# A change to a kernel

A Trainium2 kernel in Tile. Each change is traced through the code before it is run; then its result is given, and at the end why.

## The inputs

From the reference program:

~~~python
D_MODEL = 2048
BATCH = 1
SEQ = 256
DEPTH = 1
D_MIX = D_MODEL
ATTN_WIDTH = D_MIX // 2
SSM_WIDTH = D_MIX - ATTN_WIDTH
DIFF_HEAD_DIM = 64
N_DIFF_HEADS = ATTN_WIDTH // (2 * DIFF_HEAD_DIM)
SSM_GROUP = 16
N_SSM_GROUPS = SSM_WIDTH // SSM_GROUP
SSM_STATE = 64
D_FF = ((8 * D_MODEL) // 3 + 255) // 256 * 256
Q_BLOCK = 128
DT_MIN = 1e-3
DT_MAX = 1e-1
LN_EPS = 1e-5
RMS_EPS = 1e-5
DEEPNORM_ALPHA = (2 * DEPTH) ** 0.25
DEEPNORM_BETA = (8 * DEPTH) ** -0.25
FFN_RES_WEIGHT = 0.5
N_SUBLAYERS = 3
IN_COLS = 3 * ATTN_WIDTH + SSM_WIDTH
kernel_name = 'hymba_style_diffattn_s5_macaron_deepnorm_adaln'
~~~

The reference program's inputs, by name, type and shape:

~~~text
x: float32 [1, 256, 2048]
c: float32 [1, 2048]
w_cond: float32 [1, 2048, 18432]
b_cond: float32 [1, 18432]
ffn1_w1: float32 [1, 2048, 5632]
ffn1_w3: float32 [1, 2048, 5632]
ffn1_w2: float32 [1, 5632, 2048]
w_in: float32 [1, 2048, 4096]
lambda_q1: float32 [1, 64]
lambda_k1: float32 [1, 64]
lambda_q2: float32 [1, 64]
lambda_k2: float32 [1, 64]
subln_g: float32 [1, 128]
ssm_a_re: float32 [1, 64, 64]
ssm_a_im: float32 [1, 64, 64]
ssm_log_dt: float32 [1, 64]
ssm_b_re: float32 [1, 64, 64, 16]
ssm_b_im: float32 [1, 64, 64, 16]
ssm_c_re: float32 [1, 64, 16, 64]
ssm_c_im: float32 [1, 64, 16, 64]
ssm_d: float32 [1, 1024]
glu_w: float32 [1, 1024, 1024]
glu_b: float32 [1, 1024]
w_out: float32 [1, 2048, 2048]
ffn2_w1: float32 [1, 2048, 5632]
ffn2_w3: float32 [1, 2048, 5632]
ffn2_w2: float32 [1, 5632, 2048]
ln_g: float32 [1, 3, 2048]
ln_b: float32 [1, 3, 2048]
~~~

## The kernel

This version passes the check below. Parts that the changes do not touch are left out, as marked.

~~~python
import math
from contextlib import ExitStack
import numpy as np
import concourse.bass as bass
import concourse.tile as tile
from concourse import mybir
from concourse.masks import make_identity
F32 = mybir.dt.float32
F32R = mybir.dt.float32r
I32 = mybir.dt.int32
AF = mybir.ActivationFunctionType
ALU = mybir.AluOpType
AX = mybir.AxisListType
D = 2048
T = 256
F = 5632
NK = D // 128
NF = F // 128
ALPHA = 2.0 ** 0.25
EPS = 1e-5
LAMBDA_INIT = 0.8 - 0.6 * math.exp(0.0)
PIECES = ((0, 16), (16, 16), (32, 12))
NH = 8
NG = 32
NSLAB = 14
GVB = 4
CH = 1024
RAW = 6
AHEAD = 4
NKO = 6
PEQ = 0
R_F1 = 2.5
MAGIC = 12582912.0
NEG = -1.0e30
class Later:
    def __init__(self, engine):
        self.engine, self.ops = engine, []
    def __getattr__(self, name):
        def call(out, *a, **k):
            n = 1
            for d in out.shape[1:]:
                n *= d
            self.ops.append((0.07 + n / 960.0, lambda: getattr(self.engine, name)(out, *a, **k)))
        return call
    def take(self):
        ops, self.ops = self.ops, []
        return ops
class Job:
    def __init__(self, mm, src, post=None):
        self.mm, self.src = mm, src
        self.pre, self.post = [], [post] if post else []
def tile_layer(tc, A, out):
    nc = tc.nc
    V, S, PE, SP, GP = nc.vector, nc.scalar, nc.tensor, nc.sync, nc.gpsimd
    with ExitStack() as ctx:
        sb = ctx.enter_context(tc.tile_pool(name="sb", bufs=1))
        ring = ctx.enter_context(tc.tile_pool(name="ring", bufs=2))
        tmp = ctx.enter_context(tc.tile_pool(name="tmp", bufs=2))
        dram = ctx.enter_context(tc.tile_pool(name="dram", bufs=1, space=bass.MemoryType.DRAM))
        psp = ctx.enter_context(tc.tile_pool(name="psp", bufs=8, space=bass.MemoryType.PSUM))
        ctx.enter_context(tc.manual_schedule())
        def psum():
            return psp.tile([128, 512], F32, tag="ps", name="ps")
        def slab(name, dt=F32):
            return sb.tile([128, D], dt, tag="slab", name=name, bufs=NSLAB)
        def small(shape, name, bufs=2, dt=F32, tag=None):
            return tmp.tile(shape, dt, tag=tag or name, name=name, bufs=bufs)
        def w1(shape, name):
            return small(shape, name, 4, tag="w1")
        def w2(shape, name):
            return small(shape, name, 3, tag="w2")
        def cells(t):
            n = [0]
            def take(name=None, w=NG, dt=F32):
                n[0] += 1
                v = t[:, (n[0] - 1) * NG:(n[0] - 1) * NG + w]
                return v.bitcast(dt) if dt != F32 else v
            return take
        ident = sb.tile([128, 128], F32, tag="ident", name="ident")
        make_identity(nc, ident)
        ones = sb.tile([128, 128], F32, tag="ones", name="ones")
        V.memset(ones, 1.0)
        mask = sb.tile([128, 384], F32, tag="mask", name="mask")
        GP.memset(mask, 0.0)
        for c0 in (0, 256):
            GP.affine_select(out=mask[:, c0:c0 + 128], in_=mask[:, c0:c0 + 128], compare_op=ALU.is_ge, fill=NEG,
                             base=0, pattern=[[-1, 128]], channel_multiplier=1)
        shapes = dict(cT=(NK,), bcT=(9, NK), lngT=(3, NK), lnbT=(3, NK), s5a=(3, NG), s5d=(8,), glub=(8,), sublng=(1,))
        sizes = {k: int(np.prod(v)) for k, v in shapes.items()}
        cst = sb.tile([128, sum(sizes.values())], F32, tag="cst", name="cst")
        SP.dma_start(cst, A["cst"])
        view, o = {}, 0
        for k, v in shapes.items():
            x = cst[:, o:o + sizes[k]]
            view[k] = x.rearrange("p (a b) -> p a b", a=v[0]) if len(v) == 2 else x
            o += sizes[k]
        cT, bcT, lngT, lnbT, s5a, s5d, glub, sublng = (view[k] for k in shapes)
        lamv = w1([128, 4, 64], "lamv")
        SP.dma_start(lamv, A["lamv"].rearrange("(o a) b -> o a b", o=1).to_broadcast([128, 4, 64]))
        sc = sb.tile([128, NK], F32, tag="sc", name="sc")
        S.activation(sc, cT, AF.Silu)
        modT = sb.tile([128, 9, NK], F32, tag="modT", name="modT")
        lam = sb.tile([128, 1], F32, tag="lam", name="lam")
        growD = dram.tile([2, D], F32, tag="growD", name="growD")
        scrA = dram.tile([8, 128, 1536], F32, tag="scrA", name="scrA")
        scrB = dram.tile([8, 128, D], F32, tag="scrB", name="scrB")
        KD = dram.tile([8, 128, 128], F32, tag="KD", name="KD")
        sD = dram.tile([1024, 4, 64], F32, tag="sD", name="sD")
        yD = dram.tile([1024, 4, 64], F32, tag="yD", name="yD")
        st = {"rate": 1.0, "credit": 0.0}
        gv_tiles, gv_order = {}, []
        bg = []
        def drain(budget=None):
            st["credit"] = 1e9 if budget is None else min(st["credit"], budget) + budget
            while bg and st["credit"] > 0.0:
                cost, f = bg.pop(0)
                f()
                st["credit"] -= cost
            if budget is None:
                st["credit"] = 0.0
        def gv_load(n):
            if n < len(gv_order) and n not in gv_tiles:
                blk, kt, h = gv_order[n]
                t = st["gv"].tile([128, 1024], F32, tag="gv", name="gv", bufs=GVB)
                SP.dma_start(t, A["w_cond"][kt * 128:(kt + 1) * 128, blk * D + h * 1024:blk * D + (h + 1) * 1024])
                gv_tiles[n] = t
        def gv_step(n):
            def go():
                for i in range(GVB):
                    gv_load(n + i)
                t = gv_tiles.pop(n)
                blk, kt, h = gv_order[n]
                if kt == 0 and h == 0:
                    st["acc"] = slab("acc")
                a = st["acc"][:, h * 1024:(h + 1) * 1024]
                if kt == 0:
                    V.tensor_scalar(a, t, sc[:, 0:1], None, op0=ALU.mult)
                else:
                    V.scalar_tensor_tensor(out=a, in0=t, scalar=sc[:, kt:kt + 1], in1=a, op0=ALU.mult, op1=ALU.add)
                gv_load(n + GVB)
            return go
        phase = ExitStack()
        ctx.enter_context(phase)
        def open_phase(name):
            phase.close()
            st["gv"] = phase.enter_context(tc.tile_pool(name=name, bufs=2))
        def mod_cols(blk, p):
            V.tensor_tensor(modT[:, blk, :], p[:, 0:NK], bcT[:, blk, :], op=ALU.add)
            if blk % 3 == 1:
                V.tensor_scalar(modT[:, blk, :], modT[:, blk, :], 1.0, None, op0=ALU.add)
        def gv_cols(blk):
            def go():
                p = psum()
                for j in range(NK):
                    PE.matmul(p[:, j:j + 1], st["acc"][:, j * 128:(j + 1) * 128], ones[:, 0:1], start=True, stop=True)
                mod_cols(blk, p)
            return go
        def gv_rows(blk):
            sub = blk // 3
            w = 1.0 if sub == 1 else 0.5
            def go():
                g = slab("G")
                for q in range(4):
                    p = psum()
                    cs = slice(q * 512, (q + 1) * 512)
                    PE.matmul(p, ones, st["acc"][:, cs], start=True, stop=False)
                    brow = w2([1, 512], "brow")
                    SP.dma_start(brow, A["bg"][sub:sub + 1, cs])
                    PE.matmul(p, ones[0:1, :], brow, start=False, stop=True)
                    V.tensor_scalar(g[:, cs], p, 1.0, w, op0=ALU.add, op1=ALU.mult)
                if sub == 1:
                    GP.dma_start(growD[0:1, :], g[0:1, :])
                else:
                    st["G"] = g
            return go
        def add_block(blk):
            for kt in range(NK):
                for h in range(2):
                    gv_order.append((blk, kt, h))
                    bg.append((1.2, gv_step(len(gv_order) - 1)))
            bg.append((4.0, lambda: None))
            bg.append((0.5, gv_rows(blk) if blk % 3 == 2 else gv_cols(blk)))
        def vexp(V, o, x, take, n=NG):
            xc, k, r, p, q = (take(w=n) for _ in range(5))
            V.tensor_scalar(xc, x, 89.0, -104.0, op0=ALU.min, op1=ALU.max)
            V.tensor_scalar(k, xc, 1.4426950408889634, MAGIC, op0=ALU.mult, op1=ALU.add)
            V.tensor_scalar(k, k, MAGIC, None, op0=ALU.subtract)
            V.scalar_tensor_tensor(r, in0=k, scalar=-0.693359375, in1=xc, op0=ALU.mult, op1=ALU.add)
            V.scalar_tensor_tensor(r, in0=k, scalar=2.12194440e-4, in1=r, op0=ALU.mult, op1=ALU.add)
            V.tensor_scalar(p, r, 1.0 / 5040.0, None, op0=ALU.mult)
            for c in (720.0, 120.0, 24.0, 6.0, 2.0, 1.0):
                V.scalar_tensor_tensor(p, in0=p, scalar=1.0 / c, in1=r, op0=ALU.add, op1=ALU.mult)
            V.tensor_scalar(k, k, 128.0, -127.0, op0=ALU.min, op1=ALU.max)
            V.tensor_scalar(q, k, 127.0, 8388608.0, op0=ALU.add, op1=ALU.mult)
            qi = take(w=n, dt=I32)
            V.tensor_copy(qi, q)
            V.scalar_tensor_tensor(o, in0=p, scalar=1.0, in1=qi.bitcast(F32), op0=ALU.add, op1=ALU.mult)
        def vsincos(V, so, co, x, take):
            k, r, z, a, b, s, c, e = (take() for _ in range(8))
            V.tensor_scalar(k, x, 2.0 / math.pi, MAGIC, op0=ALU.mult, op1=ALU.add)
            V.tensor_scalar(k, k, MAGIC, None, op0=ALU.subtract)
# ... lines 202 to 227 left out
            V.tensor_tensor(co, co, e, op=ALU.subtract)
        def cmul(V, ore, oim, ar, ai, br, bi, t1, t2, conj_im=False):
            V.tensor_tensor(t1, ar, br, op=ALU.mult)
            V.tensor_tensor(t2, ai, bi, op=ALU.mult)
            V.tensor_tensor(ore, t1, t2, op=ALU.add if conj_im else ALU.subtract)
            V.tensor_tensor(t1, ar, bi, op=ALU.mult)
            V.tensor_tensor(t2, ai, br, op=ALU.mult)
            if conj_im:
                V.tensor_tensor(oim, t2, t1, op=ALU.subtract)
            else:
                V.tensor_tensor(oim, t1, t2, op=ALU.add)
        def s5_prep():
            E = Later(V)
            p2 = cells(st["gv"].tile([128, 38 * NG], F32, tag="cells", name="cells", bufs=1))
            are, aim, ldt = s5a[:, 0, :], s5a[:, 1, :], s5a[:, 2, :]
            dt, mag, cs, sn, lr, li, kr, ki, u, v, r4, c4, s4, q1, q2, q3, q4 = (p2() for _ in range(17))
            W = {}
# ... lines 245 to 269 left out
            def wide(x, g0, g, n):
                return x[:, g0:g0 + g].unsqueeze(2).to_broadcast([128, g, n])
            def begin():
                W["a"], W["b"], W["f"] = slab("s5w"), slab("s5w"), [slab("s5f"), slab("s5f")]
                X = [W["b"][:, 0:1024], W["f"][0][:, 1024:2048]]
                W["X"] = [W["b"][:, 0:1024]] * 2
                W["est"] = W["b"][:, 1024:2048]
                GP.memset(W["b"][:, 0:1024], 0.0)
                for x in W["f"]:
                    GP.memset(x[:, 0:1280], 0.0)
                GP.dma_start(scrA[:, :, 1024:1536].rearrange("b p x -> p b x"),
                             W["b"][:, 0:512].unsqueeze(1).to_broadcast([128, 8, 512]))
                W["dI"] = W["f"][0][:, 1280:1536].rearrange("p (b x) -> p b x", b=8)
                for g in range(4):
                    sl = slice(32 * g, 32 * g + 32)
                    V.tensor_tensor(W["dI"][sl], ident[sl, sl].unsqueeze(1).to_broadcast([32, 8, 32]),
                                    s5d[sl].unsqueeze(2).to_broadcast([32, 8, 32]), op=ALU.mult)
            def v3(x, i):
                return x[:, i * 128:(i + 1) * 128].rearrange("p (g h) -> p g h", h=16)
            def quarter(q):
                def load():
                    GP.dma_start(W["f"][1][:, 1280:1792].rearrange("p (k x) -> p k x", k=4),
                                 A["s5bc"][:, :, q * 128:(q + 1) * 128])
                return load
            def quarter_ops(q):
                g0 = 8 * q
                def go():
                    B = [v3(W["f"][1][:, 1280:1792], i) for i in range(4)]
                    t = [v3(W["f"][0][:, 1536:1920], i) for i in range(3)]
                    w = [[v3(W["a"], 4 * r + j) for j in range(4)] for r in range(2)]
                    c = [[v3(W["a"], 8 + 4 * r + j) for j in range(4)] for r in range(2)]
                    W["c0"] = (B[2], t[2])
                    lrb, lib = wide(lr, g0, 8, 16), wide(li, g0, 8, 16)
                    cmul(E, w[0][3], w[1][3], wide(kr, g0, 8, 16), wide(ki, g0, 8, 16), B[0], B[1], t[0], t[1])
                    E.tensor_scalar(t[2], B[3], -1.0, None, op0=ALU.mult)
                    for i in range(4):
                        if i < 3:
                            cmul(E, w[0][2 - i], w[1][2 - i], w[0][3 - i], w[1][3 - i], lrb, lib, t[0], t[1])
                        src = (B[2], t[2]) if i == 0 else (c[0][i - 1], c[1][i - 1])
                        cmul(E, c[0][i], c[1][i], src[0], src[1], lrb, lib, t[0], t[1], True)
                    bg[0:0] = E.take()
                return go
            def pads(b):
                def go():
                    X = W["X"][b % 2].rearrange("p (r g j e h) -> p r g j e h", r=2, g=4, j=4, e=2)
                    Fv = W["f"][b % 2][:, 0:1280].rearrange("p (r g k e h) -> p r g k e h", r=2, g=4, k=5, e=2)
                    gs = slice(4 * (b % 2), 4 * (b % 2) + 4)
                    for e in range(2):
                        ps_ = slice(e * 64, e * 64 + 64)
                        for r in range(2):
                            src = W["a"][ps_, r * 512:(r + 1) * 512].rearrange("p (j g h) -> p g j h", j=4, h=16)
                            S.copy(X[ps_, r, :, :, e, :], src[:, gs])
                            src = W["a"][ps_, 1024 + r * 512:1024 + (r + 1) * 512].rearrange("p (j g h) -> p g j h",
                                                                                            j=4, h=16)
                            S.copy(Fv[ps_, r, :, 1:5, e, :], src[:, gs])
                            S.copy(Fv[ps_, r, :, 0, e, :], W["c0"][r][ps_, gs, :])
                return go
            def mats(b):
                def go():
                    X, Fb, est = W["X"][b % 2], W["f"][b % 2], W["est"]
                    for r in range(2):
                        p = psum()
                        for g in range(4):
                            PE.transpose(p[:, g * 128:(g + 1) * 128], X[:, (r * 4 + g) * 128:(r * 4 + g + 1) * 128],
                                         ident)
                        S.copy(est[:, r * 512:(r + 1) * 512], p)
                    GP.dma_start(scrA[b, :, 0:1024], est)
                    GP.dma_start(scrB[b, :, 0:1280], Fb[:, 0:1280])
                    pk = psum()
                    for g in range(4):
                        for r in range(2):
                            PE.matmul(pk[32 * g:32 * g + 32, 0:128],
                                      X[:, (r * 4 + g) * 128 + 96:(r * 4 + g) * 128 + 128],
                                      Fb[:, (r * 4 + g) * 160:(r * 4 + g) * 160 + 128],
                                      start=r == 0, stop=r == 1, tile_position=(0, 32 * g))
                    ks = small([128, 128], "ks", 2)
                    S.copy(ks, pk[:, 0:128])
                    GP.tensor_tensor(ks[:, 0:32], ks[:, 0:32], W["dI"][:, b, :], op=ALU.add)
                    GP.dma_start(KD[b], ks)
                    for j in range(4):
                        n = 128 - 32 * j
                        GP.dma_start(
                            scrA[b, 32 * j:32 * j + 32, 1024:1536].rearrange("p (g x) -> p g x", g=4)[:, :, 32 * j:128],
                            KD[b].rearrange("(g p) x -> p g x", g=4)[:, :, 0:n])
                return go
            def tables(hf):
                g0 = 16 * hf
                def go():
                    if hf == 0:
                        for k in ("a", "b", "f", "X", "est", "dI", "c0"):
                            W.pop(k)
                        W["cs"], W["rt"] = slab("tabc"), slab("tabr")
                    x = W["cs"].rearrange("p (r g c) -> p r g c", r=2, c=64)
                    R3 = W["rt"][:, 0:1024].rearrange("p (g c) -> p g c", c=64)
                    E.memset(x[:, 0, :, 0:1], 1.0)
                    E.memset(x[:, 1, :, 0:1], 0.0)
                    E.tensor_copy(R3, wide(r4, g0, 16, 64))
                    E.memset(R3[:, :, 0:1], 0.0)
                    E.tensor_copy(q1, c4)
                    E.tensor_copy(q2, s4)
                    for n in (1, 2, 4, 8, 16, 32):
                        t = [W["rt"][:, 1024 + i * 512:1024 + i * 512 + 16 * n].rearrange("p (g c) -> p g c", c=n)
                             for i in range(2)]
                        cmul(E, x[:, 0, :, n:2 * n], x[:, 1, :, n:2 * n], x[:, 0, :, 0:n], x[:, 1, :, 0:n],
                             wide(q1, g0, 16, n), wide(q2, g0, 16, n), t[0], t[1])
                        if n < 32:
                            cmul(E, q3, q4, q1, q2, q1, q2, u, v)
                            E.tensor_copy(q1, q3)
                            E.tensor_copy(q2, q4)
                    def store():
                        d = scrB[4 * hf:4 * hf + 4, :, 1280:2048].rearrange("b p (r x) -> p b r x", r=3)
                        for r in range(3):
                            src = W["cs"][:, r * 1024:(r + 1) * 1024] if r < 2 else W["rt"][:, 0:1024]
                            GP.dma_start(d[:, :, r, :], src.rearrange("p (b x) -> p b x", b=4))
                        if hf == 1:
                            W.clear()
                    bg[0:0] = E.take() + [(0.1, store)]
                return go
            def wait(n=2.5):
                return (n, lambda: None)
            rest = [(1.0, begin), (0.1, quarter(0)), wait(5.0)]
            for q in range(4):
                rest += [(0.0, quarter_ops(q)), wait(1.0)]
                for b in (2 * q, 2 * q + 1):
                    rest += [(0.1, pads(b)), wait(4.0), (0.1, mats(b)), wait(1.5)]
                if q < 3:
                    rest += [(0.1, quarter(q + 1)), wait(4.0)]
            rest += [(0.0, tables(0)), (0.0, tables(1))]
            return first, rest
        def lam_prep():
            pr = w1([128, 2, 64], "lampr")
            V.tensor_tensor(pr, lamv[:, 0:4:2, :], lamv[:, 1:4:2, :], op=ALU.mult)
            sm, ex = small([128, 2], "lams", 1), small([128, 2], "lame", 1)
            V.tensor_reduce(sm, pr, axis=AX.X, op=ALU.add)
            vexp(V, ex, sm, cells(w1([128, 256], "lamc")), 2)
            V.tensor_tensor(lam, ex[:, 0:1], ex[:, 1:2], op=ALU.subtract)
            V.tensor_scalar(lam, lam, LAMBDA_INIT, None, op0=ALU.add)
        class Stream:
            def __init__(self):
                self.jobs, self.q, self.raws, self.parts = [], [], {}, {}
                self.ld = self.sp = self.done = 0
            def add(self, jobs):
                self.q += jobs
            def load_to(self, k):
                while self.ld < min(k, len(self.q)):
                    t = ring.tile([128, CH], F32, tag="raw", name="raw", bufs=RAW)
                    src = self.q[self.ld].src
                    SP.dma_start(t if len(src.shape) == 2 else t.rearrange("p (a b) -> p a b", a=src.shape[1]), src)
                    self.raws[self.ld] = t
                    self.ld += 1
            def split_to(self, k):
                while self.sp < min(k, len(self.q)):
                    self.load_to(self.sp + 1)
                    raw = self.raws.pop(self.sp)
                    hi = ring.tile([128, CH], F32R, tag="hi", name="hi", bufs=AHEAD)
                    lo = ring.tile([128, CH], F32R, tag="lo", name="lo", bufs=AHEAD)
                    S.copy(hi, raw)
                    V.tensor_tensor(lo, raw, hi.bitcast(F32), op=ALU.subtract)
                    self.parts[self.sp] = (hi, lo)
                    self.sp += 1
                    self.load_to(self.sp + RAW)
            def run(self, n):
                for _ in range(n):
                    j = self.q[self.done]
                    for f in j.pre:
                        f()
                    j.mm(*self.parts.pop(self.done))
                    for f in j.post:
                        f()
                    self.done += 1
                    self.split_to(self.done + AHEAD)
                    drain(st["rate"])
        stream = Stream()
        def pairs(name):
            return [slab(name + "h", F32R) for _ in range(2)], [slab(name + "l", F32R) for _ in range(2)]
        def kx(tiles, k, t0=0, t1=T):
            return tiles[k // 8][:, (k % 8) * T + t0:(k % 8) * T + t1]
        def put(hi, lo, src, scale, bias):
            f = w1([128, T], "uf")
            S.activation(f, src, AF.Identity, scale=scale, bias=bias)
            V.tensor_copy(hi, f)
            V.tensor_tensor(lo, f, hi.bitcast(F32), op=ALU.subtract)
        def form_a(p, hi, lo, UH, UL, k0, first, last):
            for k in range(8):
                w = hi[:, k * 128:(k + 1) * 128]
                PE.matmul(p, w, kx(UH, k0 + k), start=first and k == 0, stop=False)
                PE.matmul(p, w, kx(UL, k0 + k), start=False, stop=False)
            for k in range(8):
                PE.matmul(p, lo[:, k * 128:(k + 1) * 128], kx(UH, k0 + k), start=False, stop=last and k == 7)
        def form_b(pd, hi, lo, AH, AL, k0, first, last):
            for i in range(2):
                w = hi[:, i * 512:(i + 1) * 512]
                for t in range(2):
                    PE.matmul(pd[t], kx(AH, k0 + i, t * 128, t * 128 + 128), w, start=first and i == 0, stop=False)
                    PE.matmul(pd[t], kx(AL, k0 + i, t * 128, t * 128 + 128), w, start=False, stop=False)
            for i in range(2):
                for t in range(2):
                    PE.matmul(pd[t], kx(AH, k0 + i, t * 128, t * 128 + 128), lo[:, i * 512:(i + 1) * 512],
                              start=False, stop=last and i == 1)
        def halves(w, h):
            return w[:, h * CH:(h + 1) * CH]
# ... lines 471 to 478 left out
        def residual(t, db, p):
            cs = slice(db * 512, (db + 1) * 512)
            Y = st["Y"][t]
            r = w2([128, 512], "r")
            V.tensor_tensor(r, p, st["G"][:, cs], op=ALU.mult)
            V.tensor_tensor(Y[:, cs], r, Y[:, cs], op=ALU.add)
            V.bn_stats(st["st"][t][:, db, :], Y[:, cs])
        def ln(sub):
# ... lines 487 to 523 left out
            X = st["X"]
# ... lines 525 to 527 left out
        def new_stats():
            st["st"] = [small([128, 4, 6], f"st{t}", 1) for t in range(2)]
        def ffn(w13, w2, nko=0):
            jobs = []
            B = {}
            def mk_ko(q, f):
                def mm(hi, lo):
# ... lines 535 to 543 left out
                    for m in range(2):
                        p = B["ko", f][:, m * 256:(m + 1) * 256]
                        for k in range(4):
                            PE.matmul(p, lo[:, m * 512 + k * 128:m * 512 + (k + 1) * 128], kx(st["U"][0], 4 * q + k),
                                      start=False, stop=q == 3 and k == 3, skip_group_check=True)
                def post():
                    up_post(B.pop(("ko", f)), f)
                return Job(mm, w13[f, :, :, q * 512:(q + 1) * 512].rearrange("m p x -> p m x"),
# ... lines 552 to 561 left out
            def mk_up(ft, m, h, slot):
                def mm(hi, lo):
                    if m == 0 and h == 0:
                        B["ps"] = psum()
                    form_a(B["ps"][:, m * 256:(m + 1) * 256], hi, lo, *st["U"], 8 * h, h == 0, h == 1)
                def post():
                    up_post(B["ps"], slot)
                return Job(mm, halves(w13[ft, m], h), post if m and h else None)
            def mk_down(pi, db, c, nch, f):
                def mm(hi, lo):
                    if c == 0:
                        B["pd"] = [psum(), psum()]
                    form_b(B["pd"], hi, lo, *st["H"], c * 2, c == 0, c == nch - 1)
                def post():
                    cs = slice(db * 512, (db + 1) * 512)
                    if pi == 0 and db == 0:
# ... lines 578 to 587 left out
            def z(t):
                def go():
                    Y, X = st["Y"][t], st["X"][t]
                    V.tensor_tensor(Y, Y, st["G"], op=ALU.mult)
                    V.scalar_tensor_tensor(out=Y, in0=X, scalar=ALPHA, in1=Y, op0=ALU.mult, op1=ALU.add)
                return go
# ... lines 594 to 607 left out
        def mixer():
            jobs = []
            M = {}
            def mk_s(t, hf):
                def mm(hi, lo):
                    if hf == 0:
                        M["ps"] = psum()
                    form_a(M["ps"][:, 0:256], hi, lo, *st["U"], 8 * hf, hf == 0, hf == 1)
                def post():
                    s = w1([128, 4, 64], "sT")
                    S.copy(s, M["ps"][:, 0:256].rearrange("p (c i) -> p i c", i=4))
# ... lines 619 to 629 left out
            def mk_qk(h, which, hf):
                def mm(hi, lo):
                    if hf == 0:
                        M["ps"] = psum()
                    form_a(M["ps"][:, 0:256], hi, lo, *st["U"], 8 * hf, hf == 0, hf == 1)
                def post():
                    if h == 0:
                        M[which] = slab(which)
                    S.copy(M[which][:, h * T:(h + 1) * T], M["ps"][:, 0:256])
                return Job(mm, halves(A["win_a"][8 + 2 * h + (which == "k")], hf), post if hf else None)
            def mk_v(db, c):
                def mm(hi, lo):
                    if c == 0:
                        M["pd"] = [psum(), psum()]
                    form_b(M["pd"], hi, lo, *st["U"], c * 2, c == 0, c == 7)
                def post():
                    if db == 0:
                        M["v"] = slab("v")
                    for t in range(2):
                        S.copy(M["v"][:, t * 1024 + db * 512:t * 1024 + (db + 1) * 512], M["pd"][t])
                return Job(mm, halves(A["win_v"][db, c // 2], c % 2), post if c == 7 else None)
            def s5_load(b):
                def go():
                    e, m = slab("s5e"), st["gv"].tile([128, D], F32, tag="s5m", name="s5m")
                    GP.dma_start(e[:, 0:1536], scrA[b])
                    GP.dma_start(m, scrB[b])
                    M["b", b] = (e, m)
                return go
            def s5_in(b):
                def go():
                    e, m = M["b", b]
                    cs, sn, r4 = (m[:, 1280 + 256 * i:1536 + 256 * i] for i in range(3))
                    p = psum()
                    for r in range(2):
                        for g in range(4):
                            PE.matmul(p[:, r * 256 + g * 64:r * 256 + (g + 1) * 64],
                                      e[:, r * 512 + g * 128:r * 512 + (g + 1) * 128],
                                      M["U4"][:, (4 * b + g) * 64:(4 * b + g + 1) * 64], start=True, stop=True)
                    a, c = w2([128, 2, 256], "sa"), w2([128, 2, 256], "sb")
                    bc = cs.unsqueeze(1).to_broadcast([128, 2, 256])
                    bs = sn.unsqueeze(1).to_broadcast([128, 2, 256])
                    pv = p.rearrange("p (r x) -> p r x", r=2)
                    V.tensor_tensor(a, pv, bc, op=ALU.mult)
                    V.tensor_tensor(c, pv, bs, op=ALU.mult)
                    V.tensor_tensor(a[:, 0, :], a[:, 0, :], c[:, 1, :], op=ALU.add)
                    V.tensor_tensor(a[:, 1, :], a[:, 1, :], c[:, 0, :], op=ALU.subtract)
                    for r in range(2):
                        V.tensor_tensor_scan(c[:, r, :], r4, a[:, r, :], 0.0, op0=ALU.mult, op1=ALU.add)
                    d = w2([128, 2, 256], "sd")
                    V.tensor_tensor(a, c, bc, op=ALU.mult)
                    V.tensor_tensor(d, c, bs, op=ALU.mult)
                    h = e[:, 1536:2048].rearrange("p (r g c) -> p r g c", r=2, g=4)
                    GP.memset(h[:, :, :, 0:1], 0.0)
                    V.tensor_tensor(h[:, 0, :, 1:64], a[:, 0, :].rearrange("p (g c) -> p g c", c=64)[:, :, 0:63],
                                    d[:, 1, :].rearrange("p (g c) -> p g c", c=64)[:, :, 0:63], op=ALU.subtract)
                    V.tensor_tensor(h[:, 1, :, 1:64], a[:, 1, :].rearrange("p (g c) -> p g c", c=64)[:, :, 0:63],
                                    d[:, 0, :].rearrange("p (g c) -> p g c", c=64)[:, :, 0:63], op=ALU.add)
                    M["h", b] = h
                return go
            def s5_out(b):
                def go():
                    e, m = M.pop(("b", b))
                    h = M.pop(("h", b))
                    p = psum()
                    for g in range(4):
                        o = p[:, g * 64:(g + 1) * 64]
                        PE.matmul(o, e[:, 1024 + g * 128:1024 + (g + 1) * 128], M["U4"][:, (4 * b + g) * 64:(4 * b + g + 1) * 64],
                                  start=True, stop=False)
                        for r in range(2):
                            PE.matmul(o, m[:, r * 640 + g * 160 + 32:r * 640 + (g + 1) * 160],
                                      h[:, r, g, 0:64], start=False, stop=r == 1)
                    y = w1([128, 4, 64], "y4")
                    S.copy(y, p[:, 0:256].rearrange("p (g c) -> p g c", c=64))
                    for i in range(4):
                        GP.dma_start(yD[b * 128:(b + 1) * 128, i, :].rearrange("(g p) c -> p g c", p=32),
                                     y[32 * i:32 * i + 32])
# ... lines 706 to 716 left out
            def scores(h):
                def go():
                    q, k = M["q"], M["k"]
                    mx, sm = small([128, 2, 2], "mx"), small([128, 2, 2], "sm")
                    pr = st["gv"].tile([128, 2, 384], F32, tag="pr", name="pr")
                    for c in range(2):
                        p = psum()
                        rows = slice(64 * c, 64 * c + 64)
                        PE.matmul(p[:, 0:128], q[rows, h * T:h * T + 128], k[rows, h * T:h * T + 128],
                                  start=True, stop=True)
                        PE.matmul(p[:, 128:384], q[rows, h * T + 128:h * T + 256], k[rows, h * T:(h + 1) * T],
                                  start=True, stop=True)
                        V.tensor_tensor(pr[:, c, :], p[:, 0:384], mask, op=ALU.add)
                    V.tensor_reduce(mx[:, :, 0], pr[:, :, 0:128], axis=AX.X, op=ALU.max)
                    V.tensor_reduce(mx[:, :, 1], pr[:, :, 128:384], axis=AX.X, op=ALU.max)
                    nb = small([128, 2, 2], "nb")
                    V.tensor_scalar(nb, mx, -0.125, None, op0=ALU.mult)
                    for c in range(2):
                        for t, cs in enumerate((slice(0, 128), slice(128, 384))):
                            S.activation(pr[:, c, cs], pr[:, c, cs], AF.Exp, scale=0.125, bias=nb[:, c, t:t + 1],
                                         accum_out=sm[:, c, t:t + 1])
                    ri, nl = small([128, 2, 2], "ri"), small([128, 2], "nl")
                    V.reciprocal(ri, sm)
                    V.tensor_scalar(nl, ri[:, 1, :], lam, -1.0, op0=ALU.mult, op1=ALU.mult)
                    for t, cs in enumerate((slice(0, 128), slice(128, 384))):
                        S.mul(pr[:, 1, cs], pr[:, 1, cs], nl[:, t:t + 1])
                        V.scalar_tensor_tensor(out=pr[:, 0, cs], in0=pr[:, 0, cs], scalar=ri[:, 0, t:t + 1],
                                               in1=pr[:, 1, cs], op0=ALU.mult, op1=ALU.add)
                    M["w", h] = pr
                return go
            def w_turn(h):
                def go():
                    pr = M.pop(("w", h))
                    if h % 4 == 0:
                        M["wT", h // 4] = slab("wT")
                    p = psum()
                    for i in range(3):
                        PE.transpose(p[:, i * 128:(i + 1) * 128], pr[:, 0, i * 128:(i + 1) * 128], ident)
                    S.copy(M["wT", h // 4][:, (h % 4) * 384:(h % 4 + 1) * 384], p[:, 0:384])
# ... lines 756 to 785 left out
            def mk_glu(j):
                def mm(hi, lo):
                    M["ps"] = psum()
                    form_a(M["ps"][:, 0:256], hi, lo, M["gh"], M["gl"], 0, True, True)
                def post():
                    s = w1([128, T], "sg")
                    S.activation(s, M["ps"][:, 0:256], AF.Sigmoid, bias=glub[:, j:j + 1])
# ... lines 793 to 798 left out
            def mk_o(db, c):
                def mm(hi, lo):
                    if c == 0:
                        M["pd"] = [psum(), psum()]
                    form_b(M["pd"], hi, lo, M["AH"], M["AL"], c * 2, c == 0, c == 7)
                def post():
                    for t in range(2):
                        residual(t, db, M["pd"][t])
                return Job(mm, halves(A["wout"][db, c // 2], c % 2), post if c == 7 else None)
            def z():
                st["G"] = slab("G")
                GP.dma_start(st["G"], growD[0:1, :].to_broadcast([128, D]))
                st["Y"] = [slab("Y"), slab("Y")]
                new_stats()
                for t in range(2):
                    S.mul(st["Y"][t], st["X"][t], ALPHA)
# ... lines 815 to 822 left out
            for b in range(8):
                jobs[16 + 5 * b if b > 1 else 14 + b].pre.insert(0, s5_load(b))
                jobs[22 + 5 * b].pre.append(s5_in(b))
                jobs[26 + 5 * b].pre.append(s5_out(b))
            for h in range(NH):
                jobs[24 + 5 * h].pre.append(scores(h))
                jobs[28 + 5 * h if h < 7 else 64].pre.append(w_turn(h))
            jobs[64].pre += [s5_gelu, av, o_turn]
            jobs[66].pre.append(z)
            return jobs
        open_phase("ph0")
        fill, rest = s5_prep()
        fill.insert(0, (0.5, lam_prep))
        def g0_load(n):
            if n < 64 and ("g0", n) not in st:
                q, kt = divmod(n, NK)
                t = st["gv"].tile([128, 1024], F32, tag="gv", name="gv", bufs=GVB)
                SP.dma_start(t.rearrange("p (b x) -> p b x", b=2),
                             A["w_cond"][kt * 128:(kt + 1) * 128, 0:2 * D]
                             .rearrange("p (b q x) -> p b q x", b=2, q=4)[:, :, q, :])
                st["g0", n] = t
        def g0_step(n):
            q, kt = divmod(n, NK)
            for i in range(GVB):
                g0_load(n + i)
            t = st["g0", n]
            st["g0", n] = True
            on_pe = q < PEQ
            w = 512 if on_pe else 1024
            if kt == 0:
                st["acc0", q] = w2([128, 512], "acc0") if on_pe else slab("acc0")
                st["p0", q] = psum()
                V.tensor_scalar(st["acc0", q][:, 0:w], t[:, 0:w], sc[:, 0:1], None, op0=ALU.mult)
            else:
                V.scalar_tensor_tensor(out=st["acc0", q][:, 0:w], in0=t[:, 0:w], scalar=sc[:, kt:kt + 1],
                                       in1=st["acc0", q][:, 0:w], op0=ALU.mult, op1=ALU.add)
            p = st["p0", q]
            if on_pe:
                for j in range(4):
                    PE.matmul(p[:, 4 + j:5 + j], t[:, 512 + j * 128:640 + j * 128], sc[:, kt:kt + 1],
                              start=kt == 0 and j == 0, stop=kt == NK - 1, skip_group_check=True)
            if kt == NK - 1:
                for j in range(4 if on_pe else 8):
                    PE.matmul(p[:, j:j + 1], st["acc0", q][:, j * 128:(j + 1) * 128], ones[:, 0:1],
                              start=not on_pe and j == 0, stop=True, skip_group_check=True)
        def g0_end(q):
            ks = slice(4 * q, 4 * q + 4)
            p = st["p0", q]
            V.tensor_tensor(modT[:, 0, ks], p[:, 0:4], bcT[:, 0, ks], op=ALU.add)
            V.scalar_tensor_tensor(out=modT[:, 1, ks], in0=p[:, 4:8], scalar=1.0, in1=bcT[:, 1, ks],
                                   op0=ALU.add, op1=ALU.add)
            for k in range(4 * q, 4 * q + 4):
                put(kx(st["U"][0], k), kx(st["U"][1], k), kx(xT, k), modT[:, 1, k:k + 1], modT[:, 0, k:k + 1])
        parts = [ffn(A["f1w13"], A["f1w2"], NKO), mixer(), ffn(A["f2w13"], A["f2w2"])]
        for p in parts:
            stream.add(p)
        new_stats()
        st["U"] = pairs("U")
        xT = [slab("xT"), slab("xT")]
        st["rate"] = 0.0
        def fill1():
            for _ in range(2):
                if fill:
                    fill.pop(0)[1]()
        def steps(a, b):
            for n in range(a, b):
                if n < 64:
                    g0_step(n)
                    if n == 1:
                        for i in range(2):
                            SP.dma_start(xT[i].rearrange("p (k t) -> p k t", t=T), A["xT"][:, 8 * i:8 * i + 8, :])
                    if n > 1:
                        fill1()
        nj = NKO
        steps(0, 18)
        stream.load_to(RAW)
        for q in range(4):
            g0_end(q)
            if q == 0:
                stream.split_to(AHEAD)
            for i in range(nj):
                a, b = 18 + 16 * q + (16 * i) // nj, 18 + 16 * q + (16 * i + 16) // nj
                stream.q[stream.done].post.append(lambda a=a, b=b: steps(a, b))
                stream.run(1)
        while fill:
            fill1()
        bg.extend(fill)
        bg.extend(rest)
        for b in (2, 4, 3, 5, 7):
            add_block(b)
        def load_x():
            st["X"] = [slab("X"), slab("X")]
            for t in range(2):
                SP.dma_start(st["X"][t], A["x"][t * 128:(t + 1) * 128, :])
        stream.q[140].post.append(load_x)
        st["rate"] = R_F1 / 2
        stream.run(len(parts[0]) - 4 * nj)
        drain()
        open_phase("ph1")
        ln(0)
        st["rate"] = 1.5
        stream.run(64)
        open_phase("ph2")
        add_block(6)
        st["rate"] = 1.25
        stream.run(40)
        drain()
        ln(1)
        add_block(8)
        st["rate"] = 0.3
        new_stats()
        stream.run(len(parts[2]))
        drain()
        ln(2)
def layout(inp):
    a = {k: np.asarray(v) for k, v in inp.items()}
    o = {}
    x = a["x"][0]
    o["x"] = x
    o["xT"] = x.T.reshape(NK, 128, T).transpose(1, 0, 2)
    o["cT"] = a["c"][0].reshape(NK, 128).T
    o["w_cond"] = a["w_cond"][0]
    o["bcT"] = a["b_cond"][0].reshape(9, NK, 128).transpose(2, 0, 1)
    o["bg"] = a["b_cond"][0].reshape(9, D)[2::3]
    o["lng"], o["lnb"] = a["ln_g"][0], a["ln_b"][0]
    o["lngT"] = a["ln_g"][0].reshape(3, NK, 128).transpose(2, 0, 1)
    o["lnbT"] = a["ln_b"][0].reshape(3, NK, 128).transpose(2, 0, 1)
    for i in (1, 2):
        up = [a[f"ffn{i}_w{j}"][0].reshape(NK, 128, NF, 128).transpose(2, 1, 0, 3) for j in (1, 3)]
        o[f"f{i}w13"] = np.stack(up, 1).reshape(NF, 2, 128, D)
        o[f"f{i}w2"] = (a[f"ffn{i}_w2"][0].reshape(NF // 4, 4, 128, 4, 512).transpose(3, 0, 2, 1, 4)
                        .reshape(4, NF // 4, 128, D))
    def cols(w):
        return w.reshape(-1, 128, w.shape[1] // 128, 128).transpose(2, 1, 0, 3)
    def blocks(w):
        return (w.reshape(-1, 4, 128, w.shape[1] // 512, 512).transpose(3, 0, 2, 1, 4)
                .reshape(w.shape[1] // 512, -1, 128, D))
    w = a["w_in"][0]
    q, k, s = (cols(w[:, i:i + 1024]) for i in (0, 1024, 3072))
    o["win_a"] = np.concatenate([s, np.stack([q, k], 1).reshape(16, 128, NK, 128)]).reshape(24, 128, D)
    o["win_v"] = blocks(w[:, 2048:3072])
    o["gluw"] = cols(a["glu_w"][0]).reshape(4, 2, 128, 1024).transpose(0, 2, 1, 3).reshape(4, 128, D)
# ... lines 965 to 968 left out
    def states(v):
        return v.reshape((32, 2, 64) + v.shape[2:]).swapaxes(0, 1).swapaxes(1, 2).reshape((128, 32) + v.shape[2:])
# ... lines 971 to 979 left out
def kernel(**inputs):
# ... lines 981 to 984 left out
    aps = {k: nc.dram_tensor(f"in_{k}_dram", v.shape, mybir.dt.from_np(v.dtype), kind="ExternalInput").ap()
           for k, v in arrays.items()}
    out = nc.dram_tensor("out_0_dram", (T, D), F32, kind="ExternalOutput").ap()
# ... lines 988 to 992 left out
~~~

## The check

Each version is built for the chip and then run in the instruction-level simulator with its race detector on. The run must end, and the outputs must be finite and agree with the reference within bounds. A version can fail by a data race, a semaphore race, a deadlock, NaN or inf, wrong values, a read of memory that it has not written, or a refusal by the build. The simulator fills memory that was never written with NaN and refuses most reads of bytes that still belong to an earlier tile. Tile gives a tile its slot at its first write; tiles of one tag take their slots in the order in which the code first writes them, while other ready work may be reordered; a deadlock over slots is found when the kernel is built.

## Change 1, to the kernel above

~~~diff
--- before.py
+++ after.py
@@ -25,11 +25,11 @@
 NSLAB = 14
 GVB = 4
 CH = 1024
-RAW = 6
+RAW = 4
 AHEAD = 4
 NKO = 6
 PEQ = 0
-R_F1 = 2.5
+R_F1 = (0.9, 1.0)
 MAGIC = 12582912.0
 NEG = -1.0e30
 class Later:
@@ -107,20 +107,23 @@
         KD = dram.tile([8, 128, 128], F32, tag="KD", name="KD")
         sD = dram.tile([1024, 4, 64], F32, tag="sD", name="sD")
         yD = dram.tile([1024, 4, 64], F32, tag="yD", name="yD")
-        st = {"rate": 1.0, "credit": 0.0}
+        st = {"rate": (0.0, 0.0)}
         gv_tiles, gv_order = {}, []
-        bg = []
-        def drain(budget=None):
-            st["credit"] = 1e9 if budget is None else min(st["credit"], budget) + budget
-            while bg and st["credit"] > 0.0:
-                cost, f = bg.pop(0)
-                f()
-                st["credit"] -= cost
-            if budget is None:
-                st["credit"] = 0.0
+        bg, bg5 = [], []
+        credit = {0: 0.0, 1: 0.0}
+        def drain(*budgets):
+            for i, q in enumerate((bg, bg5)):
+                b = budgets[i] if budgets else 1e9
+                credit[i] = min(credit[i], b) + b
+                while q and credit[i] > 0.0:
+                    cost, f = q.pop(0)
+                    f()
+                    credit[i] -= cost
+                if not budgets:
+                    credit[i] = 0.0
         def gv_load(n):
             if n < len(gv_order) and n not in gv_tiles:
-                blk, kt, h = gv_order[n]
+                blk, h, kt = gv_order[n]
                 t = st["gv"].tile([128, 1024], F32, tag="gv", name="gv", bufs=GVB)
                 SP.dma_start(t, A["w_cond"][kt * 128:(kt + 1) * 128, blk * D + h * 1024:blk * D + (h + 1) * 1024])
                 gv_tiles[n] = t
@@ -129,10 +132,10 @@
                 for i in range(GVB):
                     gv_load(n + i)
                 t = gv_tiles.pop(n)
-                blk, kt, h = gv_order[n]
-                if kt == 0 and h == 0:
-                    st["acc"] = slab("acc")
-                a = st["acc"][:, h * 1024:(h + 1) * 1024]
+                blk, h, kt = gv_order[n]
+                if kt == 0:
+                    st["acc", blk, h] = st["gv"].tile([128, 1024], F32, tag="acc", name="acc")
+                a = st["acc", blk, h]
                 if kt == 0:
                     V.tensor_scalar(a, t, sc[:, 0:1], None, op0=ALU.mult)
                 else:
@@ -144,42 +147,49 @@
         def open_phase(name):
             phase.close()
             st["gv"] = phase.enter_context(tc.tile_pool(name=name, bufs=2))
-        def mod_cols(blk, p):
-            V.tensor_tensor(modT[:, blk, :], p[:, 0:NK], bcT[:, blk, :], op=ALU.add)
-            if blk % 3 == 1:
-                V.tensor_scalar(modT[:, blk, :], modT[:, blk, :], 1.0, None, op0=ALU.add)
-        def gv_cols(blk):
+        def gv_sum(blk, h):
             def go():
-                p = psum()
-                for j in range(NK):
-                    PE.matmul(p[:, j:j + 1], st["acc"][:, j * 128:(j + 1) * 128], ones[:, 0:1], start=True, stop=True)
-                mod_cols(blk, p)
-            return go
-        def gv_rows(blk):
-            sub = blk // 3
-            w = 1.0 if sub == 1 else 0.5
-            def go():
-                g = slab("G")
-                for q in range(4):
+                a = st.pop(("acc", blk, h))
+                if blk % 3 < 2:
+                    p = psum()
+                    ks = slice(8 * h, 8 * h + 8)
+                    for j in range(8):
+                        PE.matmul(p[:, j:j + 1], a[:, j * 128:(j + 1) * 128], ones[:, 0:1], start=True, stop=True)
+                    V.tensor_tensor(modT[:, blk, ks], p[:, 0:8], bcT[:, blk, ks], op=ALU.add)
+                    if blk % 3 == 1:
+                        V.tensor_scalar(modT[:, blk, ks], modT[:, blk, ks], 1.0, None, op0=ALU.add)
+                    return
+                sub = blk // 3
+                if h == 0:
+                    st["g"] = slab("G")
+                g = st["g"]
+                for q in range(2 * h, 2 * h + 2):
                     p = psum()
                     cs = slice(q * 512, (q + 1) * 512)
-                    PE.matmul(p, ones, st["acc"][:, cs], start=True, stop=False)
+                    PE.matmul(p, ones, a[:, (q % 2) * 512:(q % 2 + 1) * 512], start=True, stop=False)
                     brow = w2([1, 512], "brow")
                     SP.dma_start(brow, A["bg"][sub:sub + 1, cs])
                     PE.matmul(p, ones[0:1, :], brow, start=False, stop=True)
-                    V.tensor_scalar(g[:, cs], p, 1.0, w, op0=ALU.add, op1=ALU.mult)
-                if sub == 1:
-                    GP.dma_start(growD[0:1, :], g[0:1, :])
-                else:
-                    st["G"] = g
+                    V.tensor_scalar(g[:, cs], p, 1.0, 1.0 if sub == 1 else 0.5, op0=ALU.add, op1=ALU.mult)
+                if h == 1:
+                    st.pop("g")
+                    if sub == 1:
+                        GP.dma_start(growD[0:1, :], g[0:1, :])
+                    else:
+                        st["G"] = g
             return go
-        def add_block(blk):
-            for kt in range(NK):
+        def add_block(*blks):
+            late = None
+            for blk in blks:
                 for h in range(2):
-                    gv_order.append((blk, kt, h))
-                    bg.append((1.2, gv_step(len(gv_order) - 1)))
-            bg.append((4.0, lambda: None))
-            bg.append((0.5, gv_rows(blk) if blk % 3 == 2 else gv_cols(blk)))
+                    for kt in range(NK):
+                        gv_order.append((blk, h, kt))
+                        bg.append((1.2, gv_step(len(gv_order) - 1)))
+                        if kt == 3 and late:
+                            bg.append((0.3, late))
+                    late = gv_sum(blk, h)
+            bg.append((3.0, lambda: None))
+            bg.append((0.3, late))
         def vexp(V, o, x, take, n=NG):
             xc, k, r, p, q = (take(w=n) for _ in range(5))
             V.tensor_scalar(xc, x, 89.0, -104.0, op0=ALU.min, op1=ALU.max)
@@ -307,7 +317,7 @@
                             cmul(E, w[0][2 - i], w[1][2 - i], w[0][3 - i], w[1][3 - i], lrb, lib, t[0], t[1])
                         src = (B[2], t[2]) if i == 0 else (c[0][i - 1], c[1][i - 1])
                         cmul(E, c[0][i], c[1][i], src[0], src[1], lrb, lib, t[0], t[1], True)
-                    bg[0:0] = E.take()
+                    bg5[0:0] = E.take()
                 return go
             def pads(b):
                 def go():
@@ -383,7 +393,7 @@
                             GP.dma_start(d[:, :, r, :], src.rearrange("p (b x) -> p b x", b=4))
                         if hf == 1:
                             W.clear()
-                    bg[0:0] = E.take() + [(0.1, store)]
+                    bg5[0:0] = E.take() + [(0.1, store)]
                 return go
             def wait(n=2.5):
                 return (n, lambda: None)
@@ -408,17 +418,18 @@
             def __init__(self):
                 self.jobs, self.q, self.raws, self.parts = [], [], {}, {}
                 self.ld = self.sp = self.done = 0
+                self.limit = 10 ** 6
             def add(self, jobs):
                 self.q += jobs
             def load_to(self, k):
-                while self.ld < min(k, len(self.q)):
+                while self.ld < min(k, len(self.q), self.limit):
                     t = ring.tile([128, CH], F32, tag="raw", name="raw", bufs=RAW)
                     src = self.q[self.ld].src
                     SP.dma_start(t if len(src.shape) == 2 else t.rearrange("p (a b) -> p a b", a=src.shape[1]), src)
                     self.raws[self.ld] = t
                     self.ld += 1
             def split_to(self, k):
-                while self.sp < min(k, len(self.q)):
+                while self.sp < min(k, len(self.q), self.limit):
                     self.load_to(self.sp + 1)
                     raw = self.raws.pop(self.sp)
                     hi = ring.tile([128, CH], F32R, tag="hi", name="hi", bufs=AHEAD)
@@ -438,7 +449,7 @@
                         f()
                     self.done += 1
                     self.split_to(self.done + AHEAD)
-                    drain(st["rate"])
+                    drain(*st["rate"])
         stream = Stream()
         def pairs(name):
             return [slab(name + "h", F32R) for _ in range(2)], [slab(name + "l", F32R) for _ in range(2)]
@@ -851,12 +862,15 @@
             w = 512 if on_pe else 1024
             if kt == 0:
                 st["acc0", q] = w2([128, 512], "acc0") if on_pe else slab("acc0")
-                st["p0", q] = psum()
+                if on_pe:
+                    st["p0", q] = psum()
                 V.tensor_scalar(st["acc0", q][:, 0:w], t[:, 0:w], sc[:, 0:1], None, op0=ALU.mult)
             else:
                 V.scalar_tensor_tensor(out=st["acc0", q][:, 0:w], in0=t[:, 0:w], scalar=sc[:, kt:kt + 1],
                                        in1=st["acc0", q][:, 0:w], op0=ALU.mult, op1=ALU.add)
-            p = st["p0", q]
+            if not on_pe and kt == NK - 1:
+                st["p0", q] = psum()
+            p = st.get(("p0", q))
             if on_pe:
                 for j in range(4):
                     PE.matmul(p[:, 4 + j:5 + j], t[:, 512 + j * 128:640 + j * 128], sc[:, kt:kt + 1],
@@ -879,7 +893,7 @@
         new_stats()
         st["U"] = pairs("U")
         xT = [slab("xT"), slab("xT")]
-        st["rate"] = 0.0
+        st["rate"] = (0.0, 0.0)
         def fill1():
             for _ in range(2):
                 if fill:
@@ -893,43 +907,46 @@
                             SP.dma_start(xT[i].rearrange("p (k t) -> p k t", t=T), A["xT"][:, 8 * i:8 * i + 8, :])
                     if n > 1:
                         fill1()
+                    if (n + GVB) % NK == NK - 1:
+                        stream.limit = NKO * ((n + GVB) // NK + 1)
+                        if stream.limit > 3 * NKO:
+                            stream.limit = 10 ** 6
+                        stream.load_to(stream.sp + RAW)
         nj = NKO
+        stream.limit = 0
         steps(0, 18)
-        stream.load_to(RAW)
         for q in range(4):
             g0_end(q)
-            if q == 0:
-                stream.split_to(AHEAD)
+            stream.split_to(stream.done + AHEAD)
             for i in range(nj):
                 a, b = 18 + 16 * q + (16 * i) // nj, 18 + 16 * q + (16 * i + 16) // nj
                 stream.q[stream.done].post.append(lambda a=a, b=b: steps(a, b))
                 stream.run(1)
         while fill:
             fill1()
-        bg.extend(fill)
-        bg.extend(rest)
-        for b in (2, 4, 3, 5, 7):
-            add_block(b)
+        bg5.extend(fill)
+        bg5.extend(rest)
+        add_block(4, 3, 7, 2, 5)
         def load_x():
             st["X"] = [slab("X"), slab("X")]
             for t in range(2):
                 SP.dma_start(st["X"][t], A["x"][t * 128:(t + 1) * 128, :])
-        stream.q[140].post.append(load_x)
-        st["rate"] = R_F1 / 2
+        stream.q[185].post.append(load_x)
+        st["rate"] = R_F1
         stream.run(len(parts[0]) - 4 * nj)
         drain()
         open_phase("ph1")
         ln(0)
-        st["rate"] = 1.5
+        st["rate"] = (1.5, 0.0)
         stream.run(64)
         open_phase("ph2")
         add_block(6)
-        st["rate"] = 1.25
+        st["rate"] = (1.25, 0.0)
         stream.run(40)
         drain()
         ln(1)
         add_block(8)
-        st["rate"] = 0.3
+        st["rate"] = (0.3, 0.0)
         new_stats()
         stream.run(len(parts[2]))
         drain()
~~~

### Trace

1. Hunks in order.
- Constants: `RAW` 6→4 (tag "raw"); `R_F1` becomes a pair.
- `drain`: one list becomes `bg` and `bg5`, each with its own credit.
- `gv_order` runs (blk, h, kt); the accumulator leaves tag "slab" for tag "acc" ([128,1024], 2 slots, phase pool).
- `gv_sum(blk, h)` replaces `gv_cols`/`gv_rows`; `add_block` takes several blocks and delays each sum to kt==3 of the next half.
- `quarter_ops` and `tables` prepend to `bg5`.
- `Stream` gets `limit`; `run` calls `drain(*st["rate"])`.
- `g0_step`: `psum()` moves to kt==15.
- Startup: `limit` is raised at certain n, and `split_to` runs for each q.
- Block order becomes 4,3,7,2,5; `load_x` moves from job 140 to 185; rates become pairs.

2. Does the space grow? Raw loses 2 x 4096 = 8192 bytes per partition. The acc tag adds 2 x 4096 = 8192 in ph0 and ph2. The totals there equal the passing ones. Before ph1 opens, `drain()` empties both lists, so ph1 takes no acc. Closed by equality in bytes.

3. Does `drain` lose work? `for i, q in enumerate((bg, bg5))` holds the list objects. `bg5[0:0] = E.take()` edits the same object in place, so prepended operations run next. With budget 0.0, credit stays 0 and nothing runs. With no arguments credit is about 1e9 and both lists empty. The rate pair is unpacked, and every later rate assignment is a pair. Closed.

4. Can acc run out of its 2 slots? Half 0 writes acc0 for kt 0..15. Half 1 writes acc1 from kt 0; after its kt 3, `late` pops and reads acc0. Half 2 then needs a slot, and acc0's last reader is already emitted. The last half is summed after the 3.0 wait. At most two are live. The gv tag holds n..n+3 and loads n+4 only after step n, so it stays at four.

5. Are the indices in `gv_sum` right? Columns: `ks = slice(8*h, 8*h+8)` with eight 128-wide pieces of a half, giving modT columns 0..7 and 8..15. Each matmul is single-shot with start=True; the Trainium skill (PSUM page) says `first_mm` clears bits but not data, so earlier columns keep their values. Rows: h=0 gives q=0,1 and h=1 gives q=2,3; `q % 2` picks offset 0 or 512, while `cs` picks q*512 in g and bg. All four quarters of g are written before `st["G"] = g` or the growD DMA. That DMA reads g after all four writes in code order, and Tile carries the dependency.

6. Can `limit` starve a job? n=11: (15)%16==15, limit 6. n=27: 12. n=43: 18. n=59: 24 > 18, so 10**6. First trip: `load_to(0+4)` at n=11, then `split_to(4)`, which also loads up to 6. Jobs 0..5 need sp up to 6. n=27 lies in `steps(26, 28)`, the post of job 3, before job 6. n=43 is in the post of job 9, before job 12. n=59 is in the post of job 15, before job 18. After each post, `split_to(self.done + AHEAD)` runs. So `parts.pop` always finds its entry. Raw: ld never exceeds sp+4, matching four slots. hi/lo hold sp-done ≤ 4.

7. PSUM slots with the late `p0`: q=0 allocates at n=15, and `g0_end(0)` reads it. Six ko banks then open; p0(1) comes at n=31, making seven of eight. Before kt 15, `st.get` returns None, unused because PEQ=0. `g0_end(1)` comes after steps up to 33, so n=31 is done. The final trip n=63 lies in q=2's `steps`, which reach 65. Closed.

8. Slab slots, by job number. `ffn` has 44*4 + 4*11*2 = 264 jobs: piece 0 is 0..95, piece 1 is 96..191, piece 2 is 192..263 with its downs from 240. After 24 jobs, U 4 + H 4 + s5 4 = 12; Y near job 71 makes 14. The passing kernel has that same moment.
The s5 cost at rate 1.0: start 6.1; four quarters of about 22.4 plus 12.3; two tables of about 14.7; total about 137. It ends near job 161, leaving U 4 + H 4 + Y 2 = 10.
`st["g"]` of block 2: 7 halves x 19.2 + 4.8 + about 2 = 141; /0.9 = 157, job 181: 11 slabs. X at 185: 13. g of block 5: about 180/0.9 = 200, job 224: 14. U is released after job 239. So the peak is 14 = NSLAB. Is H doubled between pieces? The H lines are partly left out, but piece 1's downs end at 191 before piece 2's first up post, if jobs follow PIECES order. The passing kernel also held U, H, Y, X, G and acc = 14 there. No excess appears.

9. Is `st["G"]` set before ffn's `z` and `residual` read it? Block 2's second half is summed at 153.6 + 4.8 + 2.4 = 160.8; /0.9 = 179, job about 203. Previously it was about 180/1.25 = 144 jobs, job 168. `z` needs the Y sums of pieces 0 and 1, so it cannot belong before job 191, and `residual` in the last piece starts after job 240. `z`'s exact place is in left-out lines. Between 192 and 202 it would raise a missing key; near 240 it is safe. No printed line puts it in the narrow window. X at 185 precedes 191 either way.

10. Are the other blocks ready? modT 3 and 4 are needed by ln(0) and modT 7 by ln(1), all after `drain()`. growD row 0 (block 5) is read in the mixer's `z`, also after that drain. Block 6 completes by the drain before ln(1). Block 8 at 0.3 per job costs 38.4 + 0.3 + 3.0 + 0.3 = 42, and with the 8.8 that `ln(1)` queues ahead of it, it is done about job 169 of 264.

11. The pr tile of ph1: `scores(7)` is at mixer job 59 and `w_turn(7)` at job 64, after ph2 opens. Acc and gv are first written in the drain after job 64, later in code than the transposes. Tile has that reader before the new writers. Closed.

12. Weighing: no certain fault was found. The riskiest new access is ffn `z` reading `st["G"]`, now produced near job 203; its consumer `residual` in the last piece is safe, being at job 240 or later. The second is the 14-slab peak near job 224, which just fits. The forecast is that the version passes, with the left-out place of `z` as the remaining doubt.

Verdict before the run: it passes the check (chance of passing: 80 in 100).

### Result

The version passed the check.

## Why change 1 passed

A near version deadlocked:

~~~text
DeadlockException: Deadlock detected!
Tile Y_3031 (needed by I-3033, InstTensorCopy from kernel.py::593) is waiting for a slot of tag 'slab' of pool 'sb' (bufs=14); all of that tag's slots are held by G_2334, Hh_1141, Hh_1142, Hl_1143, Hl_1144, Uh_108, Uh_109, Ul_110, Ul_111, Y_3030, s5f_1382, s5f_1383, s5w_1380, s5w_1381.
Tile raw_3038 (needed by I-3039, InstDMACopy from kernel.py::428) is waiting for a slot of tag 'raw' (without tag= or offset=, a tile's tag is its name) of pool 'ring' (bufs=4); all of that tag's slots are held by raw_2951, raw_2969, raw_2990, raw_3011.
If the tiles on a line above must be live at the same time, raise bufs= for their tag or give some of them another tag.
[cut]
~~~

From that version to this one:

~~~diff
--- before.py
+++ after.py
@@ -30,5 +30,5 @@
 NKO = 6
 PEQ = 0
-R_F1 = (0.9, 0.7)
+R_F1 = (0.9, 1.0)
 MAGIC = 12582912.0
 NEG = -1.0e30
@@ -927,10 +927,10 @@
         bg5.extend(fill)
         bg5.extend(rest)
-        add_block(2, 4, 3, 5, 7)
+        add_block(4, 3, 7, 2, 5)
         def load_x():
             st["X"] = [slab("X"), slab("X")]
             for t in range(2):
                 SP.dma_start(st["X"][t], A["x"][t * 128:(t + 1) * 128, :])
-        stream.q[140].post.append(load_x)
+        stream.q[185].post.append(load_x)
         st["rate"] = R_F1
         stream.run(len(parts[0]) - 4 * nj)
~~~

The place most easily broken is the "slab" tag, with `NSLAB = 14`, when Y is first written at the end of the first `db` in the first piece. With 24 jobs of six ko columns, 40 up jobs and 8 down jobs, that is about job 71. The live slabs then are U 4, H 4, s5w/s5f 4 and Y 2: exactly 14.

The near version called `add_block(2, 4, 3, 5, 7)`. Block 2 takes `slab("G")` after 20 steps of 1.2, at 0.9 a job about 27 jobs past job 24, near job 51. Its reader comes much later. The message lists the outcome: G_2334, four U, four H, four s5 and Y_3030 hold all 14, and Y_3031 waits. The full raw ring is likely a consequence.

`add_block(4, 3, 7, 2, 5)` puts six halves of blocks 4, 3 and 7 first; these need modT columns and phase-pool acc tiles but no slab. G then starts near job 181. By then `tables(0)` has popped the s5 slabs (near job 132) and the tables are stored (near 161). X at job 185 makes 13, and block 5's g near 224 makes 14. The rule, 14 slots and a wait when all are held, comes from the code and the message. The job numbers are computed, not run.

On a chip. No chip run of this version is shown, and a pass in the simulator leaves that open.

The trace in hindsight. The forecast was right. Step 8 decided it: it counted 14 at "Y near job 71", ended s5 near job 161 and placed block 2's g at 181, so G and the s5 slabs never overlap. The recount agrees: s5 costs about 137, and 141/0.9 is 157 jobs after job 24. 

Step 12 ranked the job 224 peak and `z` above the job 71 moment that the near run broke, and did not say that the block order protects it. Step 8 inferred H's lifetime partly from left-out lines; the message's four H tiles support its count of four in the first piece, but say nothing of the change from piece 1 to piece 2. Step 9 rested on the left-out place of `z`; the pass settles that `st["G"]` exists when it is read.

To carry over. When background work is reordered or split into parallel queues over one slot tag, place each long-lived tile's first write and last read on a common job count and add up the live tiles at every moment that was already full, here the first write of Y.
